# A change to a kernel

A Trainium2 kernel in raw Bass. Each change is traced through the code before it is run; then its result is given, and at the end why.

## The inputs

From the reference program:

~~~python
D_MODEL = 1024
BATCH = 1
SEQ = 256
DEPTH = 2
GRID_W = 64
CTX_LEN = 256
EPS = 1e-6
N_HEADS = 8
Q_LORA = 384
KV_LORA = 256
QK_NOPE = 64
QK_ROPE = 32
V_HEAD = 64
ROPE_BASE = 10000.0
Q_BLOCK = 128
ATTN_SCALE = (QK_NOPE + QK_ROPE) ** -0.5
HY_WIDTH = 512
HY_EMB = 17
HY_FILTER_HIDDEN = 64
HY_DECAY_MIN = -math.log(1e-2) / 1.5
HY_DECAY_MAX = -math.log(1e-2) / 0.3
D_FF = 2816
N_EXPERTS = 8
TOP_K = 2
N_DENSE = (DEPTH + 1) // 2
N_MOE = DEPTH // 2
KV_START = Q_LORA
HY_START = KV_START + KV_LORA + QK_ROPE
GATE_START = HY_START + 3 * HY_WIDTH
IN_COLS = GATE_START + 2 * D_MODEL
DEPTH_2 = 1
CHUNK = 64
LEFT_CHUNKS = 8
BAND = (LEFT_CHUNKS + 1) * CHUNK
ATT_HEADS = 8
ATT_HEAD_DIM = 64
ATT_WIDTH = ATT_HEADS * ATT_HEAD_DIM
MAX_REL = 128
LRU_WIDTH = D_MODEL
LRU_BLOCKS = 16
LRU_BLOCK = LRU_WIDTH // LRU_BLOCKS
CONV_WIDTH = 4
LRU_C = 8.0
N_SUB = 3
PROJ_SIZES = (ATT_WIDTH, ATT_WIDTH, ATT_WIDTH, LRU_WIDTH, LRU_WIDTH, D_MODEL, D_MODEL)
def setup_inputs(seed=0):
    out = dict(first_inputs(seed))
    for name, value in second_inputs(seed + 1).items():
        if name != "x":
            out[name + "_2"] = value
    return out
def setup_inputs(seed=0):
    import zlib
    import numpy as np
    out = dict(_drawn_inputs(seed))
    spreads = {}
    factors = {'ctx': 3.884,
     'norm1_g': 4.102,
     'norm2_g': 16.256,
     'q_norm_g': 8.0,
     'kv_norm_g': 8.0,
     'hy_short_b': 5.704,
     'hy_b1': 5.701,
     'hy_b2': 4.954,
     'hy_freq': 8.0,
     'hy_decay': 5.527,
     'final_g': 7.539,
     'norm_post_2': 8.615,
     'conv_b_2': 3.459,
     'lru_ba_2': 59.457,
     'lru_bx_2': 26.516}
    for name, (base, spread) in spreads.items():
        noise = np.random.default_rng([zlib.crc32(name.encode()), seed]).standard_normal(out[name].shape)
        drawn = base * np.exp(spread * noise) if base else spread * noise
        out[name] = __import__('jax').numpy.asarray(drawn.astype(out[name].dtype))
    for name, factor in factors.items():
        out[name] = (out[name] * factor).astype(out[name].dtype)
    return out
~~~

## The kernel

This version passes the check below. Parts that the changes do not touch are left out, as marked.

~~~python
import math
from contextlib import ExitStack
import numpy as np
import concourse.bass as bass
from concourse import mybir
ALU = mybir.AluOpType
ACT = mybir.ActivationFunctionType
AX = mybir.AxisListType
F32 = mybir.dt.float32
F32R = mybir.dt.float32r
U32 = mybir.dt.uint32
P = 128
D = 1024
S = 256
NC = D // P
# ... lines 16 to 22 left out
DFF = 2816
# ... lines 24 to 34 left out
SLOT = TPS * P
RAW = 11
SPL = 3
# ... lines 38 to 46 left out
HSLOTS = 3 * HALF
# ... lines 48 to 50 left out
GB = DFF // 256
PSLOTS = GB * 4 + 2 * GB
EXTRA = 2 * S // (CAP + 1)
PASSES = NE + EXTRA
def pass_table():
    order = [("X0", 3, "D"), ("X1", 4, "D"), ("S", 5, "A")]
    for b in range(GB):
        order.append((f"GU{b}", b % 3, "D"))
        if b:
            order.append((f"HT{b-1}", 3 + (b - 1) % 2, "D"))
    order += [(f"HT{GB-1}", 3 + (GB - 1) % 2, "D"), ("DA", 6, "A"), ("DB", 7, "D")]
    order += [(f"O{j}", (5, 0, 1, 2)[j], "D") for j in range(4)]
    chunks, ends, step, rank, slot = {}, [], 0, {"A": 0, "D": 0}, 0
    last = {}
    for name, bank, owner in order:
        if name.startswith("GU"):
            for _ in range(3):
                step += 1
                ends.append(step)
        if name == "DA":
            for _ in range(2 * GB - 1):
                step += 1
                ends.append(step)
        step += 1
        if name.startswith("GU") or name == "DB":
            ends.append(step)
        rank[owner] += 1
        chunks[name] = dict(bank=bank, owner=owner, end=step, rank=rank[owner], before=last.get(bank))
        last[bank] = name
    for c in chunks.values():
        c["wraps"] = c["before"] is None
        if c["wraps"]:
            c["before"] = last[c["bank"]]
    assert len(ends) == PSLOTS
    return chunks, ends, step, rank
# ... lines 86 to 102 left out
class Plan:
# ... lines 104 to 134 left out
    def loop(self, name, times):
        assert self.tiles % TPS == 0
        s0 = self.tiles // TPS
        for i in range(SPL if s0 >= SPL else 0):
            assert self.slot_end[s0 - SPL + i] <= self.steps - (3, 1, 0)[i]
        self.caps.append(s0)
        self.loops[name] = dict(slot=s0, chunk=len(self.c), step=self.steps, A=self.rank["A"],
# ... lines 142 to 148 left out
    def passes(self):
        chunks, ends, steps, rank = pass_table()
        assert self.tiles % TPS == 0
        s0 = self.tiles // TPS
        for i in range(SPL):
            assert self.slot_end[s0 - SPL + i] <= self.steps - steps + ends[PSLOTS - SPL + i]
        assert min(self.rank["A"] - rank["A"], self.rank["D"] - rank["D"]) >= 0
        self.caps.append(s0)
        self.moe = dict(slot=s0, step=self.steps, A=self.rank["A"], D=self.rank["D"], chunks=chunks, ends=ends,
                        per=dict(step=steps, **rank))
# ... lines 159 to 161 left out
        for i in range(SPL):
            self.slot_end[s0 + PSLOTS * PASSES - SPL + i] = self.steps - steps + ends[PSLOTS - SPL + i]
        self.tiles += PSLOTS * PASSES * TPS
# ... lines 165 to 181 left out
def attention_order(label, tiles):
    items = [(hp, qt, hh) for hp in range(NH // 2) for qt in range(tiles) for hh in range(2)]
    return items
def make_plan():
    p = Plan()
    def attn(l, tiles):
# ... lines 188 to 197 left out
        if l != "B":
            names = ["S0"] + [x for i in range(n) for x in ([f"S{i+1}"] if i + 1 < n else []) + [f"PT{i}"]]
            first = p[f"{l}.S0"]["rank"]
            for k, x in enumerate(names):
# ... lines 202 to 299 left out
    p.load_at = {key: g for g, key in enumerate(p.order) if key[0] == "mod" or key[1] < p.moe["slot"]}
    assert all(p.load_at[("split", s)] == s + NMOD for s in range(p.moe["slot"] - 3, p.moe["slot"]))
# ... lines 302 to 304 left out
def build(nc, io):
# ... lines 306 to 308 left out
    with ExitStack() as ctx:
# ... lines 310 to 314 left out
        whi = sb("whi", [P, SPL, SLOT], F32R)
        wlo = sb("wlo", [P, SPL, SLOT], F32R)
# ... lines 317 to 333 left out
        M = plan.moe
        per = M["per"]
        PC = M["chunks"]
# ... lines 337 to 347 left out
        hi_ready = sem("hi_ready")
        lo_ready = sem("lo_ready")
        pe_step = sem("pe_step")
# ... lines 351 to 417 left out
        def wait_chunk(eng, name):
            eng.wait_ge(pe_step, plan[name]["end"])
# ... lines 420 to 425 left out
        def rank_of(eng, name, q, prior=False):
            c = PC[name]
            o = c["owner"]
            eng.wait_ge(free_of[o], q * per[o] + (M[o] + c["rank"] - (per[o] if prior else 0)))
        def pass_chunk(eng, name, q):
            eng.wait_ge(pe_step, q * per["step"] + (M["step"] + PC[name]["end"]))
        def pass_bank(name):
            return ps[:, PC[name]["bank"], :]
# ... lines 434 to 445 left out
        def _(sp):
# ... lines 447 to 455 left out
            def emptied(key):
                if key[0] == "mod":
                    sp.wait_ge(pe_step, plan.mod_end[key[1]])
                else:
                    sp.wait_ge(lo_ready, key[1] + 1)
            first = [k for k in plan.order if k in plan.load_at]
            for g, (kind, i) in enumerate(first):
# ... lines 463 to 466 left out
            s0 = M["slot"]
            def load_pass(q, expert):
                with sp.Fori(0, PSLOTS // RAW) as k:
                    for j in range(RAW):
                        sp.wait_ge(lo_ready, q * PSLOTS + k * RAW + (s0 - RAW + j + 1))
                        sp.dma_start(raw[:, (NMOD + s0 + j) % RAW, :],
                                     io["wsplit"][bass.ds(expert * PSLOTS + k * RAW + (s0 + j), 1)]
                                     .rearrange("o p w -> p (o w)")).then_inc(raw_in[(NMOD + s0 + j) % RAW], 16)
            def skip(q):
                for j in range(RAW):
                    r = (NMOD + s0 + j) % RAW
                    sp.wait_ge(raw_in[r], q * (16 * PSLOTS // RAW) + 16 * ((NMOD + s0 + j) // RAW))
                    sp.sem_inc(raw_in[r], 16 * PSLOTS // RAW)
            all_passes(sp, load_pass, skip)
            s1 = s0 + PASSES * PSLOTS
            gone = EXTRA * PSLOTS
            turns = (NSPLIT - s1) // RAW
            with sp.Fori(0, turns) as k:
                for j in range(RAW):
                    sp.wait_ge(lo_ready, k * RAW + (s1 - RAW + j + 1))
# ... lines 487 to 489 left out
            for s in range(s1 + turns * RAW, NSPLIT):
                sp.wait_ge(lo_ready, s - RAW + 1)
# ... lines 492 to 496 left out
        def _(pe):
            st = {"step": 0}
            def step(mm):
                mm.then_inc(pe_step, 1)
# ... lines 501 to 505 left out
            def lin(name, mov, T, norm=None):
                begin(name)
                c = plan[name]
                for i, t in enumerate(range(c["t0"], c["t1"])):
                    s, r = divmod(t, TPS)
                    if i == 0 or r == 0:
                        pe.wait_ge(lo_ready, s + 1)
                    wh = whi[:, s % SPL, r * P:(r + 1) * P]
                    wl = wlo[:, s % SPL, r * P:(r + 1) * P]
                    xh, xl = mov(i)
# ... lines 516 to 518 left out
                    last = t == c["t1"] - 1
                    pe.matmul(o, wh, xh, start=(i == 0), stop=False)
                    pe.matmul(o, wh, xl, start=False, stop=False)
                    mm = pe.matmul(o, wl, xh, start=False, stop=last)
                    if r == TPS - 1 or last:
# ... lines 524 to 561 left out
            def attention(l, tiles, qk, vt, pT, pv_rows, bufs=2):
# ... lines 563 to 576 left out
                def out(i):
                    hp, qt, hh = items[i]
                    o = f"{l}.O{i//2}"
                    if hh == 0:
# ... lines 581 to 583 left out
                    h = 2 * hp + hh
                    for c in range(nk // P):
                        mm = pe.matmul(bank(o)[64 * hh:64 * hh + 64, 0:P], vt[:, c, h * VH:(h + 1) * VH],
                                       pT[:, i % 2, c * P:(c + 1) * P], start=(c == 0), stop=(c == nk // P - 1),
                                       skip_group_check=True, tile_position=(0, 64 * hh))
                    if hh == 1:
# ... lines 590 to 596 left out
                        turn(i)
                    if i >= 1:
                        out(i - 1)
            def feed_forward(name, T, t0):
                L = plan.loops[name]
                for sem_, key in ((act_free, "A"), (dve_free, "D")):
                    pe.wait_ge(sem_, L[key])
                hid_h = view(FF_AT, HALF, T, F32R)
                hid_l = view(FF_AT + HALF * T, HALF, T, F32R)
                with pe.Fori(0, L["times"]) as q:
                    for c in range(HCHUNKS):
                        owner, rank = ("A", c // 2) if c < 2 * HALF and c % 2 == 0 else \
                            ("D", c // 2 if c < 2 * HALF else c - HALF)
                        b = c - BANKS
                        if b < 0:
                            pe.wait_ge(dve_free, q * HD + (L["D"] + 1 + b))
                        elif b < 2 * HALF and b % 2 == 0:
                            pe.wait_ge(act_free, q * HA + (L["A"] + b // 2 + 1))
                        else:
                            pe.wait_ge(dve_free, q * HD + (L["D"] + (b // 2 if b < 2 * HALF else b - HALF) + 1))
                        o = ps[:, (L["chunk"] + c) % BANKS, 0:T]
                        down = c >= 2 * HALF
                        t0_ = c * TPS if not down else 2 * HALF * TPS + (c - 2 * HALF) * HALF
                        nk = HALF if down else NC
                        for i in range(nk):
                            s, r = divmod(t0_ + i, TPS)
                            if i == 0 or r == 0:
                                pe.wait_ge(lo_ready, q * HSLOTS + (L["slot"] + s + 1))
                            if c == 0:
                                pe.wait_ge(nlo_ready, split_at(f"B.pre{name[-1]}", i + 1))
                            if c == 2 * HALF:
                                pe.wait_ge(hidlo_ready, q * HALF + (L["half"] * HALF + i + 1))
                            wh = whi[:, (L["slot"] + s) % SPL, r * P:(r + 1) * P]
                            wl = wlo[:, (L["slot"] + s) % SPL, r * P:(r + 1) * P]
                            xh, xl = (hid_h[:, i, :], hid_l[:, i, :]) if down else \
                                (hH[:, i, t0:t0 + T], hL[:, i, t0:t0 + T])
                            pe.matmul(o, wh, xh, start=(i == 0), stop=False)
                            pe.matmul(o, wh, xl, start=False, stop=False)
                            mm = pe.matmul(o, wl, xh, start=False, stop=(i == nk - 1))
                            if r == TPS - 1 or i == nk - 1:
                                mm.then_inc(pe_step, 1)
                st["step"] = plan[f"{name}.{L['times']-1}.d{NC-1}"]["end"]
            def experts(hrow):
                pe.wait_ge(act_free, M["A"])
                pe.wait_ge(dve_free, M["D"])
                xh, xl = view(4864, NC, P, F32R), view(5888, NC, P, F32R)
                hid32 = view(7424, 2, 256)
                hh, hl = view(7936, 2 * GB, P, F32R), view(10752, 2 * GB, P, F32R)
                sel, selw, selT = view(4096, 2, P), view(4352, 2, P), arena[:, 4608:4864]
                yrow = arena[:, 13568:14592]
                def one(q, expert):
                    def free(name):
                        rank_of(pe, PC[name]["before"], q, PC[name]["wraps"])
# ... lines 650 to 655 stand in the diff
                        for k in range(4):
                            for t in range(2):
                                mm = pe.matmul(pass_bank(f"X{i}")[:, k * P:(k + 1) * P],
                                               hrow[:, t, (4 * i + k) * P:(4 * i + k + 1) * P], sel[:, t, :],
                                               start=(t == 0), stop=(t == 1), skip_group_check=True)
                        mm.then_inc(pe_step, 1)
                    free("S")
                    for t in range(2):
                        mm = pe.transpose(pass_bank("S")[:, t * P:(t + 1) * P], selw[:, t, :], ident)
                    mm.then_inc(pe_step, 1)
                    rank_of(pe, "X1", q)
                    def turn(b):
                        free(f"HT{b}")
                        rank_of(pe, f"GU{b}", q)
                        for j in range(2):
                            mm = pe.transpose(pass_bank(f"HT{b}")[:, j * P:(j + 1) * P],
                                              hid32[:, b % 2, j * P:(j + 1) * P], ident)
# ... lines 673 to 688 stand in the diff
                    free("DA")
                    free("DB")
# ... lines 691 to 705 stand in the diff
                    for j in range(4):
                        free(f"O{j}")
                        for i in range(2):
                            n = 2 * j + i
                            mm = pe.matmul(pass_bank(f"O{j}")[:, i * S:(i + 1) * S], yrow[:, n * P:(n + 1) * P],
                                           selT, start=True, stop=True, skip_group_check=True)
                        mm.then_inc(pe_step, 1)
                def skip(q):
                    pe.wait_ge(pe_step, q * per["step"] + M["step"])
                    pe.sem_inc(pe_step, per["step"])
                all_passes(pe, one, skip)
                st["step"] = M["step"] + PASSES * per["step"]
                pe.wait_ge(act_free, M["A"] + PASSES * per["A"])
                pe.wait_ge(dve_free, M["D"] + PASSES * per["D"])
            pe.wait_ge(cact_ready, 1)
            def filters(stage):
                for l in range(2):
                    W = FILTER_AT[l]
                    if stage == 0:
                        pe.wait_ge(filt_in, 16 * 5 * 2)
                        begin(f"f{l}.a")
                        step(pe.matmul(bank(f"f{l}.a")[0:FH, 0:S], filter_work(l, 0, 64)[0:EMB],
                                       filter_work(l, 128, 256)[0:EMB], start=True, stop=True))
                    if stage == 1:
                        begin(f"f{l}.b")
                        pe.wait_ge(filt_a, 1 + l)
                        step(pe.matmul(bank(f"f{l}.b")[0:FH, 0:S], filter_work(l, 64, 64), filter_work(l, 384, 256),
                                       start=True, stop=True))
                    if stage == 2:
                        pe.wait_ge(filt_a, 5 + l)
                        for t in range(4):
                            begin(f"f{l}.h{t}")
                            w3 = W["w"] + (t % 2) * 512
                            step(pe.matmul(bank(f"f{l}.h{t}"), filter_work(l, 640 + (t // 2) * P, P),
                                           arena[0:FH, w3:w3 + 512], start=True, stop=True))
                    if stage == 3:
                        begin(f"f{l}.sum")
                        pe.wait_ge(filt_d, 7 + l)
                        ab = view(W["w"], 4, 512)
                        for c in range(HYC):
                            for t in range(4):
                                mm = pe.matmul(bank(f"f{l}.sum")[:, c:c + 1], ab[:, t, c * P:(c + 1) * P],
                                               ones[:, 0:1], start=(t == 0), stop=(t == 3))
                        step(mm)
                    if stage == 4:
                        pe.wait_ge(filt_d, 9 + l)
                        Fm = C("F").rearrange("p (t f) -> p t f", t=2)
                        hsum, hdif, h1 = view(W["w"], 2, 512), view(W["w"] + 1024, 2, 512), view(W["h"], 4, 512)
                        for f in range(4):
                            begin(f"f{l}.K{f}")
                            o = bank(f"f{l}.K{f}")
                            src = hsum if f < 2 else hdif
                            for t in range(2):
# ... lines 759 to 770 left out
            for l, q0, T in LAYERS:
# ... lines 772 to 792 left out
                for i in range(4):
                    begin(f"{L}.uv{i}")
                    pe.wait_ge(lo_ready, s + 1)
                    o = bank(f"{L}.uv{i}")
                    for k in range(KVC):
                        wh, wl = (w[:, s % SPL, k * 512:(k + 1) * 512] for w in (whi, wlo))
                        xh, xl = (x[:, k, i * P:(i + 1) * P] for x in (ckvh, ckvl))
                        pe.matmul(o, xh, wh, start=(k == 0), stop=False)
                        pe.matmul(o, xl, wh, start=False, stop=False)
                        mm = pe.matmul(o, xh, wl, start=False, stop=(k == KVC - 1))
# ... lines 803 to 812 left out
                def qk(hp, qt, hh):
                    h = 2 * hp + hh
# ... lines 815 to 911 left out
            for j in range(3):
# ... lines 913 to 915 left out
                else:
# ... lines 917 to 920 left out
                    for k in range(NC):
                        s = plan["B.v0"]["t0"] // TPS + k // 2
                        pe.wait_ge(lo_ready, s + 1)
                        for i in range(2):
                            o = bank(f"B.v{i}")
                            wh, wl = (w[:, s % SPL, (k % 2) * 512:(k % 2 + 1) * 512] for w in (whi, wlo))
                            xh, xl = (x[:, k, S + i * P:S + (i + 1) * P] for x in (hH, hL))
                            pe.matmul(o, xh, wh, start=(k == 0), stop=False)
                            pe.matmul(o, xl, wh, start=False, stop=False)
                            mm = pe.matmul(o, xh, wl, start=False, stop=(k == NC - 1))
# ... lines 931 to 937 left out
                    def qk(hp, qt, hh):
                        nk = (qt + 1) * P
                        r = slice(64 * hh, 64 * hh + 64)
# ... lines 941 to 948 left out
                    for n in range(NC):
                        for i, nm in enumerate(("ra", "rx")):
# ... lines 951 to 968 left out
        def splitter(one):
            st = {"s": 0}
            def ahead(name):
# ... lines 972 to 976 left out
                for s in range(st["s"], min(cap, max(done + SPL, -(-plan.c[c]["t1"] // TPS)))):
# ... lines 978 to 987 left out
        def _(act):
# ... lines 989 to 992 left out
            def split_hi(s):
                g = load_no(s)
                act.wait_ge(raw_in[g % RAW], 16 * (g // RAW + 1))
                if s >= SPL:
                    act.wait_ge(pe_step, plan.slot_end[s - SPL])
                act.activation(whi[:, s % SPL, :], raw[:, g % RAW, :], ACT.Copy).then_inc(hi_ready, 1)
# ... lines 999 to 1063 left out
                    wait_free(act, f"{l}.bh{n-2}")
                evac(f"{l}.gh{n}", lambda o: act.activation(sgh[:, n % 2, :], o[:, 0:T], ACT.Sigmoid))
                ahead(f"{l}.bh{n}")
            def feed_forward(name, T):
                L = plan.loops[name]
                assert st["s"] == L["slot"]
                hid_h = view(FF_AT, HALF, T, F32R)
                sg = view(FF_AT + 2 * HALF * T, 2, T)
                h32 = view(FF_AT + 2 * HALF * T + 2 * T, 2, T)
                ends = [plan.slot_end[L["slot"] + s] - L["step"] for s in range(HSLOTS)]
                steps = ends[-1]
                with act.Fori(0, L["times"]) as q:
                    def hi(s):
                        g = NMOD + L["slot"] + s
                        act.wait_ge(raw_in[g % RAW], q * (16 * HSLOTS // RAW) + 16 * (g // RAW + 1))
                        e = ends[s - SPL] if s >= SPL else ends[HSLOTS + s - SPL] - steps
                        act.wait_ge(pe_step, q * steps + (L["step"] + e))
                        act.activation(whi[:, (L["slot"] + s) % SPL, :], raw[:, g % RAW, :], ACT.Copy)\
                           .then_inc(hi_ready, 1)
                    def silu(f):
                        c = plan.c[L["chunk"] + 2 * f]
                        act.wait_ge(pe_step, q * steps + c["end"])
                        if f >= 2:
                            act.wait_ge(dve_free, q * HD + (L["D"] + f - 1))
                        act.activation(sg[:, f % 2, :], ps[:, (L["chunk"] + 2 * f) % BANKS, 0:T], ACT.Silu)\
                           .then_inc(act_free, 1)
                    def hid_hi(f):
                        act.wait_ge(dve_free, q * HD + (L["D"] + f + 1))
                        act.activation(hid_h[:, f, :], h32[:, f % 2, :], ACT.Copy).then_inc(hidhi_ready, 1)
                    for f in range(HALF):
                        hi(2 * f)
                        hi(2 * f + 1)
                        if f >= 1:
                            silu(f - 1)
                        if f >= 2:
                            hid_hi(f - 2)
                    hi(2 * HALF)
                    silu(HALF - 1)
                    hid_hi(HALF - 2)
                    hi(2 * HALF + 1)
                    hid_hi(HALF - 1)
                    for s in range(2 * HALF + 2, HSLOTS):
                        hi(s)
                st["s"] = L["slot"] + HSLOTS * L["times"]
            def experts():
                xh = view(4864, NC, P, F32R)
                sg = view(6912, 2, 256)
                hh = view(7936, 2 * GB, P, F32R)
                assert st["s"] == M["slot"]
                def one(q, expert):
                    def hi(s):
                        g = NMOD + M["slot"] + s
                        act.wait_ge(raw_in[g % RAW], q * (16 * PSLOTS // RAW) + 16 * (g // RAW + 1))
                        e = M["ends"][s - SPL] if s >= SPL else M["ends"][PSLOTS + s - SPL] - per["step"]
                        act.wait_ge(pe_step, q * per["step"] + (M["step"] + e))
                        act.activation(whi[:, (M["slot"] + s) % SPL, :], raw[:, g % RAW, :], ACT.Copy)\
                           .then_inc(hi_ready, 1)
                    def turned(b):
                        pass_chunk(act, f"HT{b}", q)
                        act.activation(hh[:, 2 * b:2 * b + 2, :], pass_bank(f"HT{b}")[:, 0:2 * P]
                                       .rearrange("p (j t) -> p j t", j=2), ACT.Copy).then_inc(hthi_ready, 1)
                    for s in range(SPL):
                        hi(s)
                    for i in range(2):
                        pass_chunk(act, f"X{i}", q)
                        act.activation(xh[:, 4 * i:4 * i + 4, :], pass_bank(f"X{i}")
                                       .rearrange("p (k t) -> p k t", k=4), ACT.Copy).then_inc(xhi_ready, 1)
                    pass_chunk(act, "S", q)
                    act.activation(arena[:, 4608:4864], pass_bank("S")[:, 0:S], ACT.Copy).then_inc(act_free, 1)
                    for b in range(GB):
                        for s in range(4 * b + 3, 4 * b + 6):
                            hi(s)
                        pass_chunk(act, f"GU{b}", q)
                        if b >= 2:
                            rank_of(act, f"GU{b-2}", q)
                        act.activation(sg[:, b % 2, :], pass_bank(f"GU{b}")[:, 0:256], ACT.Silu).then_inc(silu_ready, 1)
                        hi(4 * b + 6)
                        if b:
                            turned(b - 1)
                    turned(GB - 1)
                    for s in range(4 * GB + 3, PSLOTS):
                        hi(s)
                    pass_chunk(act, "DA", q)
                    act.activation(arena[:, 13568:14080], pass_bank("DA"), ACT.Copy).then_inc(act_free, 1)
                def skip(q):
                    for sem_, n, base in ((hi_ready, PSLOTS, M["slot"]), (xhi_ready, 2, 0), (act_free, per["A"], M["A"]),
                                          (silu_ready, GB, 0), (hthi_ready, GB, 0)):
                        act.wait_ge(sem_, q * n + base)
                        act.sem_inc(sem_, n)
                all_passes(act, one, skip)
                st["s"] = M["slot"] + PASSES * PSLOTS
            act.wait_ge(vec_in, 16)
            act.activation(Vv("c3"), Vv("c3"), ACT.Silu).then_inc(cact_ready, 1)
            act.wait_ge(lam_abs, 1)
            e_lam = small[:, 32:40]
            act.activation(e_lam, e_lam, ACT.Exp).then_inc(lam_exp, 1)
            mods = [0]
            def side():
                b = mods[0]
                if b < NMODB:
                    if b >= 2:
                        wait_chunk(act, f"modT{b-2}")
                    if st["s"]:
                        ahead(f"mod{b}")
                    wait_chunk(act, f"mod{b}")
                    act.activation(modrow[:, b % 2, :], bank(f"mod{b}"), ACT.Copy).then_inc(act_free, 1)
                mods[0] = b + 1
            for b in range(FIRST_MOD + 1):
                side()
                if b < 2:
# ... lines 1174 to 1298 left out
            act.wait_ge(dve_free, M["D"] + PASSES * per["D"])
# ... lines 1300 to 1353 left out
        def _(dve):
# ... lines 1355 to 1359 left out
            def split_lo(s):
                dve.wait_ge(hi_ready, s + 1)
                dve.tensor_tensor(wlo[:, s % SPL, :], raw[:, load_no(s) % RAW, :], whi[:, s % SPL, :].bitcast(F32),
                                  ALU.subtract).then_inc(lo_ready, 1)
            ahead, st = splitter(split_lo)
            def evac(name, *ops):
                ahead(name)
                wait_chunk(dve, name)
                for i, op in enumerate(ops):
# ... lines 1369 to 1372 left out
            def norm(label, dim, T, rst, n_of, src, gain, shift, h32, lo, hi, full=False):
                variance(label, dim, T, rst)
                normalise(label, T, rst, n_of, src, gain, shift, h32, lo, hi, full)
            def variance(label, dim, T, rst):
                evac(label, lambda o: dve.tensor_scalar(rst, o[:, 0:T], 1.0 / dim, EPS, ALU.mult, ALU.add))
            def normalise(label, T, rst, n_of, src, gain, shift, h32, lo, hi, full=False):
# ... lines 1379 to 1382 left out
                def low(n):
                    dve.wait_ge(nhi_ready, split_at(label, n + 1))
                    if shift is None or full:
                        ins = dve.tensor_tensor(lo(n), h32(n), hi(n).bitcast(F32), ALU.subtract)
                    else:
                        for r in range(streams):
                            c = slice(r * S, (r + 1) * S)
                            ins = dve.scalar_tensor_tensor(out=lo(n)[:, c], in0=h32(n)[:, c], scalar=shift(r, n),
                                                           in1=hi(n)[:, c].bitcast(F32), op0=ALU.add, op1=ALU.subtract)
                    ins.then_inc(nlo_ready, 1)
                for n in range(n_of):
# ... lines 1394 to 1404 left out
                    if lo is not None and n:
                        low(n - 1)
                if lo is not None:
# ... lines 1408 to 1422 left out
            def attention(l, tiles, scale, oh, ol):
# ... lines 1424 to 1430 left out
                def maxima(i):
                    hp, qt, hh = items[i]
# ... lines 1433 to 1435 left out
                    if B:
                        if i >= 4:
                            wait_chunk(dve, f"B.PT{i-4}")
                        dve.scalar_tensor_tensor(out=pb[:, i % 4, 0:nk], in0=s, scalar=scale,
                                                 in1=bias[:, qt * NH + 2 * hp + hh, 0:nk], op0=ALU.mult, op1=ALU.add)\
# ... lines 1441 to 1483 left out
            def merge(l, n, T, sga, sgh, mg, tmp, last):
# ... lines 1485 to 1492 left out
                if last:
# ... lines 1494 to 1496 left out
            def merged_low(k, hi, lo, mg):
                dve.wait_ge(mhi_ready, k)
                dve.tensor_tensor(lo, mg, hi.bitcast(F32), ALU.subtract).then_inc(mlo_ready, 1)
            def feed_forward(name, T, gate, acc, streams):
                L = plan.loops[name]
                assert st["s"] == L["slot"]
                sg = view(FF_AT + 2 * HALF * T, 2, T)
                h32 = view(FF_AT + 2 * HALF * T + 2 * T, 2, T)
                steps = plan.slot_end[L["slot"] + HSLOTS - 1] - L["step"]
                def turn(q):
                    def lo(s):
                        g = NMOD + L["slot"] + s
                        dve.wait_ge(hi_ready, q * HSLOTS + (L["slot"] + s + 1))
                        dve.tensor_tensor(wlo[:, (L["slot"] + s) % SPL, :], raw[:, g % RAW, :],
                                          whi[:, (L["slot"] + s) % SPL, :].bitcast(F32), ALU.subtract)\
                           .then_inc(lo_ready, 1)
                    def mul(f):
                        c = plan.c[L["chunk"] + 2 * f + 1]
                        dve.wait_ge(act_free, q * HA + (L["A"] + f + 1))
                        dve.wait_ge(pe_step, q * steps + c["end"])
# ... lines 1517 to 1520 left out
                    for f in range(HALF):
                        lo(2 * f)
                        lo(2 * f + 1)
                        if f >= 1:
                            mul(f - 1)
                    lo(2 * HALF)
                    mul(HALF - 1)
                    nxt = 2 * HALF + 1
                    for n in range(NC):
                        while nxt < min(HSLOTS, 2 * HALF + (HALF * n) // TPS + SPL):
                            lo(nxt)
                            nxt += 1
                        c = plan.c[L["chunk"] + 2 * HALF + n]
                        dve.wait_ge(pe_step, q * steps + c["end"])
# ... lines 1535 to 1543 left out
                st["s"] = L["slot"] + HSLOTS * L["times"]
# ... lines 1545 to 1565 left out
                    link(dve.scalar_tensor_tensor(out=cmb[:, 8 * t:8 * t + 8], in0=top, scalar=small[:, 20 + t:21 + t],
                                                  in1=lg, op0=ALU.mult, op1=ALU.add))
                dve.tensor_copy(small[:, 22:23], small[:, 21:22]).then_inc(comb_ready, 1)
                hrow = arena[:, 2048:4096].rearrange("p (i w) -> p i w", i=4)
                for i in range(4):
                    evac(f"hr{i}", lambda o: dve.tensor_copy(hrow[:, i, :], o))
                cnt = small[:, 24:32]
                evac("pos", lambda o: dve.tensor_copy(before, o[:, 0:16]), lambda o: dve.tensor_copy(cnt, o[:, 16:24]))
                wait_free(dve, "pos")
                link(dve.scalar_tensor_tensor(out=before, in0=before, scalar=1.0, in1=chosen, op0=ALU.add, op1=ALU.mult))
                p3 = ptab[:, 0:NE, :].rearrange("p e t -> p t e")
                w3 = wtab[:, 0:NE, :].rearrange("p e t -> p t e")
                b3, c3 = (v.rearrange("p (t e) -> p t e", t=2) for v in (before, cmb))
                dve.tensor_scalar(p3, b3, -1.0, None, ALU.add)
                link(dve.tensor_copy(w3, c3))
                over, upto = cnt, small[:, 32:40]
                link(dve.tensor_scalar(over, cnt, float(CAP), None, ALU.is_gt))
                link(dve.tensor_tensor_scan(upto, ones[:, 0:NE], over, 0.0, ALU.mult, ALU.add))
                link(dve.tensor_tensor(upto, upto, over, ALU.subtract))
                for j in range(EXTRA):
                    one = picks[:, 8 * j:8 * j + 8]
                    ins = dve.scalar_tensor_tensor(out=one, in0=upto, scalar=float(j), in1=over, op0=ALU.is_equal,
                                                   op1=ALU.mult)
                link(ins)
                for j in range(EXTRA):
                    one = picks[:, 8 * j:8 * j + 8]
                    dve.tensor_tensor(picked[:, j, 0, :], one, C("iota"), ALU.mult)
                    for t in range(2):
                        dve.tensor_tensor(picked[:, j, 1 + t, :], before[:, 8 * t:8 * t + 8], one, ALU.mult)
                        ins = dve.tensor_tensor(picked[:, j, 3 + t, :], cmb[:, 8 * t:8 * t + 8], one, ALU.mult)
                link(ins)
                for j in range(EXTRA):
                    dve.tensor_reduce(etab[:, 4 + j:5 + j], picks[:, 8 * j:8 * j + 8], AX.X, ALU.add)
                    dve.tensor_reduce(etab[:, j:j + 1], picked[:, j, 0:1, :], AX.X, ALU.add)
                    dve.tensor_reduce(ptab[:, NE + j, :], picked[:, j, 1:3, :], AX.X, ALU.add)
                    ins = dve.tensor_reduce(wtab[:, NE + j, :], picked[:, j, 3:5, :], AX.X, ALU.add)
                link(ins)
                link(dve.tensor_scalar(ptab[:, NE:PASSES, :], ptab[:, NE:PASSES, :], -1.0 - CAP, None, ALU.add))
                dve.tensor_copy(passes_i[0:1, :], etab[0:1, :]).then_inc(table_ready, 1)
            ptab = arena[:, 14848:14848 + 2 * PASSES].rearrange("p (q t) -> p q t", t=2)
            wtab = arena[:, 14912:14912 + 2 * PASSES].rearrange("p (q t) -> p q t", t=2)
            etab, picks = arena[:, 14976:14984], arena[:, 14984:14984 + 8 * EXTRA]
            picked = arena[:, 15104:15104 + 40 * EXTRA].rearrange("p (j v e) -> p j v e", v=5, e=NE)
            def experts():
                xh, xlo = view(4864, NC, P, F32R), view(5888, NC, P, F32R)
                sg, hid32 = view(6912, 2, 256), view(7424, 2, 256)
                hh, hl = view(7936, 2 * GB, P, F32R), view(10752, 2 * GB, P, F32R)
                sel, selw = view(4096, 2, P), view(4352, 2, P)
                places = arena[:, 14720:14848]
                assert st["s"] == M["slot"]
                dve.wait_ge(rt_in, 16)
                def one(q, expert):
# ... lines 1618 to 1623 stand in the diff
                        dve.wait_ge(hthi_ready, q * GB + (b + 1))
                        dve.tensor_tensor(hl[:, 2 * b:2 * b + 2, :], pass_bank(f"HT{b}")[:, 0:2 * P]
                                          .rearrange("p (j t) -> p j t", j=2), hh[:, 2 * b:2 * b + 2, :].bitcast(F32),
                                          ALU.subtract).then_inc(dve_free, 1)
                    for t in range(2):
                        place = arena[:, bass.ds(q * 2 + (14848 + t), 1)]
                        weight = arena[:, bass.ds(q * 2 + (14912 + t), 1)]
                        dve.tensor_scalar(sel[:, t, :], places, place, None, ALU.is_equal)
                        ins = dve.tensor_scalar(selw[:, t, :], places, place, weight, ALU.is_equal, ALU.mult)
                    ins.then_inc(sel_ready, 1)
                    for s in range(SPL):
                        lo(s)
                    for i in range(2):
                        dve.wait_ge(xhi_ready, q * 2 + (i + 1))
                        dve.tensor_tensor(xlo[:, 4 * i:4 * i + 4, :],
                                          pass_bank(f"X{i}").rearrange("p (k t) -> p k t", k=4),
                                          xh[:, 4 * i:4 * i + 4, :].bitcast(F32), ALU.subtract).then_inc(dve_free, 1)
                    for b in range(GB):
                        for s in range(4 * b + 3, 4 * b + 6):
                            lo(s)
                        dve.wait_ge(silu_ready, q * GB + (b + 1))
                        dve.tensor_tensor(hid32[:, b % 2, :], sg[:, b % 2, :], pass_bank(f"GU{b}")[:, 256:512],
                                          ALU.mult).then_inc(dve_free, 1)
                        lo(4 * b + 6)
                        if b:
                            turned(b - 1)
                    turned(GB - 1)
                    for s in range(4 * GB + 3, PSLOTS):
                        lo(s)
                    pass_chunk(dve, "DB", q)
                    dve.tensor_copy(arena[:, 14080:14592], pass_bank("DB")).then_inc(dve_free, 1)
                    for j in range(4):
                        pass_chunk(dve, f"O{j}", q)
                        for i in range(2):
                            n = 2 * j + i
                            xv = xs[:, n, S:2 * S]
                            ins = dve.scalar_tensor_tensor(out=xv, in0=pass_bank(f"O{j}")[:, i * S:(i + 1) * S],
                                                           scalar=mod_at(48 + 40 + n, 1), in1=xv, op0=ALU.mult,
                                                           op1=ALU.add)
                        ins.then_inc(dve_free, 1)
                def skip(q):
                    for sem_, n, base in ((lo_ready, PSLOTS, M["slot"]), (sel_ready, 1, 0),
                                          (dve_free, per["D"], M["D"])):
                        dve.wait_ge(sem_, q * n + base)
                        dve.sem_inc(sem_, n)
                all_passes(dve, one, skip)
                st["s"] = M["slot"] + PASSES * PSLOTS
            mods = [0]
            def side():
                b = mods[0] - 1
                if 0 <= b < NMODB:
                    if st["s"]:
                        ahead(f"modT{b}")
                    wait_chunk(dve, f"modT{b}")
                    o = bank(f"modT{b}").rearrange("p (q j r) -> p q r j", q=4, j=4)
                    dve.tensor_reduce(modT[:, 4 * b:4 * b + 4, :], o[:, :, 0:3, :], AX.X, ALU.add).then_inc(dve_free, 1)
                mods[0] += 1
            def add_bias(name, col, n, rs, at=0):
                wait_free(dve, f"modT{(col + n - 1) // 4}")
                for r in rs:
                    m = modT[:, col:col + n, r]
                    ins = dve.tensor_tensor(m, m, Vv(name, at, at + n), ALU.add)
                link(ins)
            def scale_vector(i, col, r, g):
                link(dve.scalar_tensor_tensor(out=dv[:, i, :], in0=modT[:, col:col + NC, r], scalar=1.0, in1=g,
                                              op0=ALU.add, op1=ALU.mult))
            def softplus():
                dve.wait_ge(lam_exp, 1)
                link(dve.tensor_scalar(a, e, 2.0, None, ALU.add))
                link(dve.reciprocal(a, a))
                link(dve.tensor_tensor(a, a, e, ALU.mult))
                link(dve.tensor_tensor(s2, a, a, ALU.mult))
# ... lines 1696 to 1912 left out
            dve.wait_ge(dve_free, M["D"] + PASSES * per["D"])
            xl = lambda n: xs[:, n, S:2 * S]
            norm("final", D, S, arena[:, 4096:4096 + S], NC, xl, lambda r, n: Vv("fg", n, n + 1), None, xl, None, None)
            fh = view(0, NC, S)
            for j in range(3):
                norm(f"B.pre{j}", D, S, arena[:, 4096:4096 + S], NC, xl, lambda r, n: dv[:, 7 + j, n:n + 1],
# ... lines 1919 to 1985 left out
                for n in range(NC):
                    link(dve.scalar_tensor_tensor(out=t32[:, n, :], in0=fh[:, n, :], scalar=dv[:, 10 + j, n:n + 1],
                                                  in1=rst, op0=ALU.mult, op1=ALU.mult))
                    dve.tensor_tensor(xl(n), xl(n), t32[:, n, :], ALU.add).then_inc(norm_ready, 1)
# ... lines 1990 to 2070 left out
def _lay_out(i):
# ... lines 2072 to 2084 left out
    for l in range(2):
# ... lines 2086 to 2104 left out
        else:
            for e in range(NE):
                g, u = (f(n)[0, e].reshape(NC, P, GB, 2, P).transpose(2, 0, 3, 1, 4)
# ... lines 2108 to 2159 left out
    for r, n in enumerate(("c_ctx", "c", "c_2")):
# ... lines 2161 to 2167 left out
    for j, n in enumerate(("lru_wa_2", "lru_wx_2")):
# ... lines 2169 to 2190 left out
~~~

## The check

Each version is built for the chip and then run in the instruction-level simulator with its race detector on. The run must end, and the outputs must be finite and agree with the reference within bounds. A version can fail by a data race, a semaphore race, a deadlock, NaN or inf, wrong values, a read of memory that it has not written, or a refusal by the build. The simulator fills memory that was never written with NaN and refuses most reads of bytes that still belong to an earlier tile. The race detector takes semaphore waits and drains, with what follows from them, as order. Queue order serves between TensorE's matmuls and transposes, except in the row-tile case below; on another engine it does not order a compute instruction's write after an earlier compute instruction's read, whatever the distance. It also counts as data races, when nothing orders them, two engines on one PSUM bank and 32-partition quadrant, reads included; two matmuls from different row tiles of one tiling mode into one bank and quadrant; and two Pool instructions in which different Q7 cores both read or both write the same 16 partitions, the cores being counted from each operand's start partition. A wait on an engine's compute instruction covers its earlier compute instructions. Most reads of SBUF or PSUM bytes last written under another tensor's name are refused, padding included.

## Change 1, to the kernel above

~~~diff
--- before.py
+++ after.py
@@ -650,6 +650,9 @@
                     def weights(s):
                         pe.wait_ge(lo_ready, q * PSLOTS + (M["slot"] + s + 1))
                         return (M["slot"] + s) % SPL
+                    def high(s):
+                        pe.wait_ge(hi_ready, q * PSLOTS + (M["slot"] + s + 1))
+                        return (M["slot"] + s) % SPL
                     pe.wait_ge(sel_ready, q + 1)
                     for i in range(2):
                         free(f"X{i}")
@@ -673,16 +676,24 @@
                         mm.then_inc(pe_step, 1)
                     for b in range(GB):
                         free(f"GU{b}")
-                        for k in range(NC):
-                            if k % 2 == 0:
-                                r = weights(4 * b + k // 2)
-                            wh, wl = (w[:, r, (k % 2) * 512:(k % 2 + 1) * 512] for w in (whi, wlo))
-                            o = pass_bank(f"GU{b}")
-                            pe.matmul(o, xh[:, k, :], wh, start=(k == 0), stop=False)
-                            pe.matmul(o, xl[:, k, :], wh, start=False, stop=False)
-                            mm = pe.matmul(o, xh[:, k, :], wl, start=False, stop=(k == NC - 1))
-                            if k % 2:
-                                mm.then_inc(pe_step, 1)
+                        o = pass_bank(f"GU{b}")
+                        def low_product(i, last):
+                            r = weights(4 * b + i)
+                            for k in (2 * i, 2 * i + 1):
+                                mm = pe.matmul(o, xh[:, k, :], wlo[:, r, (k % 2) * 512:(k % 2 + 1) * 512],
+                                               start=False, stop=(last and k % 2 == 1))
+                            return mm
+                        for i in range(4):
+                            r = high(4 * b + i)
+                            for k in (2 * i, 2 * i + 1):
+                                wh = whi[:, r, (k % 2) * 512:(k % 2 + 1) * 512]
+                                pe.matmul(o, xh[:, k, :], wh, start=(k == 0), stop=False)
+                                mm = pe.matmul(o, xl[:, k, :], wh, start=False, stop=False)
+                            if i:
+                                mm = low_product(i - 1, False)
+                            if i == 3:
+                                mm = low_product(3, True)
+                            mm.then_inc(pe_step, 1)
                         if b:
                             turn(b - 1)
                     turn(GB - 1)
@@ -691,15 +702,21 @@
                     for f in range(2 * GB):
                         if f % 2 == 0:
                             rank_of(pe, f"HT{f//2}", q)
-                        r = weights(4 * GB + f)
+                        r = high(4 * GB + f)
                         for j, name in enumerate(("DA", "DB")):
-                            wh, wl = (w[:, r, j * 512:(j + 1) * 512] for w in (whi, wlo))
-                            o = pass_bank(name)
-                            pe.matmul(o, hh[:, f, :], wh, start=(f == 0), stop=False)
-                            pe.matmul(o, hl[:, f, :], wh, start=False, stop=False)
-                            mm = pe.matmul(o, hh[:, f, :], wl, start=False, stop=(f == 2 * GB - 1))
-                            if j or f == 2 * GB - 1:
-                                mm.then_inc(pe_step, 1)
+                            wh = whi[:, r, j * 512:(j + 1) * 512]
+                            pe.matmul(pass_bank(name), hh[:, f, :], wh, start=(f == 0), stop=False)
+                            mm = pe.matmul(pass_bank(name), hl[:, f, :], wh, start=False, stop=False)
+                        last = f == 2 * GB - 1
+                        for g in ([f - 1] if f else []) + ([f] if last else []):
+                            r = weights(4 * GB + g)
+                            for j, name in enumerate(("DA", "DB")):
+                                mm = pe.matmul(pass_bank(name), hh[:, g, :], wlo[:, r, j * 512:(j + 1) * 512],
+                                               start=False, stop=(g == f))
+                                if g == f:
+                                    mm.then_inc(pe_step, 1)
+                        if not last:
+                            mm.then_inc(pe_step, 1)
                     rank_of(pe, "S", q)
                     rank_of(pe, "DA", q)
                     rank_of(pe, "DB", q)
@@ -1618,6 +1635,8 @@
                     def lo(s):
                         r = (M["slot"] + s) % SPL
                         dve.wait_ge(hi_ready, q * PSLOTS + (M["slot"] + s + 1))
+                        e = M["ends"][s + 1 - SPL] if s >= SPL - 1 else M["ends"][PSLOTS + s + 1 - SPL] - per["step"]
+                        dve.wait_ge(pe_step, q * per["step"] + (M["step"] + e))
                         dve.tensor_tensor(wlo[:, r, :], raw[:, (NMOD + M["slot"] + s) % RAW, :],
                                           whi[:, r, :].bitcast(F32), ALU.subtract).then_inc(lo_ready, 1)
                     def turned(b):
~~~

### Trace

1. Hunks in diff order.
 - PE, `high(s)`: a new helper that waits on `hi_ready` and returns the ring slot.
 - PE, gate/up loop: products with `whi` are issued after `high`. Products with `wlo` are issued one slot later through `low_product`. Bank `GU{b}` is 0, 1 or 2, and `pe_step` rises by one per slot.
 - PE, down loop: the same delay for banks 6 and 7 (`DA`, `DB`), over 22 slots.
 - DVE, `lo(s)`: a new wait on `pe_step` at `ends[s + 1 - SPL]`, or at the previous pass's entry for small s. It guards `wlo`, 3 slots.

2. Constants. GB = 2816 // 256 = 11 and PSLOTS = 44 + 22 = 66, a multiple of SPL = 3 and of RAW = 11. `pass_table` orders X0, X1, S, GU0, ... Steps are X0 = 1, X1 = 2, S = 3. For GU0, three steps are appended to `ends` (4, 5, 6) and then its end, 7. So `ends[0]` = 4, `ends[1]` = 5, `ends[2]` = 6 and `ends[3]` = 7.

3. Do the PE increments in gate/up still match the table? For i = 0 the increment sits on the `xl` product. For i = 1 and 2 it sits on the low product of i - 1. For i = 3 `mm` is overwritten by `low_product(3, True)`, and one increment follows. That is four per block, as the table has. `start` is set only at k = 0, and `stop` only on the last low product of slot 3. `low_product` is called inside its own iteration of b, so its late use of `o` and `b` is sound. Counts agree.

4. Down increments. For f = 0..20 there is one each on the last `mm`. At f = 21 the loop over g = 20, 21 increments only when g == f, once for DA and once for DB. The total is 23. The table has 21 + DA 1 + DB 1 = 23. The chunk end for DA falls on the last DA product. Counts agree, and low products of f = 20 are included before the end.

5. What does `ends[s]` now mean? Inside a gate/up block, `ends[4b+i]` for i < 3 says that `whi` of slot 4b+i and `wlo` of slot 4b+i-1 have been consumed. So `wlo` of slot s-3 is free at `ends[s-2]`, which is exactly `ends[s + 1 - SPL]`. The new DVE wait protects `wlo` from the delayed PE reads.

6. Is that wait reachable in the order that DVE runs? DVE's `one` first makes `sel` and `selw`, then `for s in range(SPL): lo(s)`, and only then the X0 and X1 subtractions that increment `dve_free`.
 - s = 0: `s >= SPL - 1` is 0 >= 2, false. The entry is `ends[64] - per["step"]`, a step of the previous pass. For q = 0 it lies below `M["step"]`, and PE has passed it.
 - s = 1: false. The entry is `ends[65] - per["step"]`, also before this pass's X0.
 - s = 2: 2 >= 2 is true. The entry is `ends[0]` = 4, so DVE waits for `pe_step` >= q * per + M["step"] + 4, the first gate/up step of this same pass.

7. Can PE reach step 4 while DVE stands in `lo(2)`? On PE, after `pe.wait_ge(sel_ready, q + 1)`, X0 (step 1), X1 (step 2) and S (step 3) can be issued. Their `free` waits look at the previous pass, or at pre-loop values for q = 0. Next on PE is `rank_of(pe, "X1", q)`, printed before `turn` and the gate/up loop. X1's owner is D and its rank is 2, so with `prior=False` PE waits for `dve_free` >= q * per["D"] + M["D"] + 2. Those two increments are on DVE's X0 and X1 subtractions, which come after `lo(2)` in DVE's stream.

8. Could another increment of `dve_free` rescue it? The base at pass entry is `M["D"]`. In `skip`, DVE itself waits for that base and adds a whole pass, but only when a pass is skipped. No other engine's printed pass code increments `dve_free`; ACT increments `act_free`. DVE does not get past its wait, so PE stays at 3 steps into the pass, and the value 4 never comes.

9. Does ACT break the cycle? ACT runs `hi(0)` to `hi(2)` against entries 63 to 65 of the previous pass, then copies X0, X1 and S to SBUF, and stops at `hi(3)`, which waits for `ends[0]` = 4 as well. It never increments `pe_step`. The cycle DVE `lo(2)` → PE gate/up step 0 → PE wait on X1 → DVE X1 subtraction is closed, in every executed pass beginning with q = 0. The lines of `all_passes` are left out, but its skip branch supplies no step inside an executed pass.

10. Would the old code also have met this? The old `lo(s)` waited on `hi_ready` alone, and `hi(2)` waits for `ends[65] - per["step"]`, an earlier-pass step. The cycle is new with the added wait.

11. Remaining place: `whi`. ACT's `hi(s)` still waits for `ends[s - SPL]`. For s = 4b+3 that step now carries only `high(4b)`, and not PE's wait on `lo_ready` for slot 4b. DVE's `lo(4b)` reads `whi` of the same ring slot. The `raw_in` wait reaches only `lo` of 11 slots before. ACT's wait on GU{b-2} covers DVE up to lo(4b-3). So ACT's overwrite has no printed order after that read: a data race. For b = 0 it needs `hi(3)`, which waits for the step that never comes, so the race is not reached.

12. Remaining place: later waits of `lo`. `lo(46)` waits for `ends[44]`, down step f = 0. PE needs HT10 issued, with hid32(10) done before `lo(46)`, and `HT0` evacuated long before. No second cycle appears there. `lo(65)` waits for f = 19, which needs only `lo` up to 62.

13. New operands: all matmuls read F32R ring slots in SBUF and write the same PSUM banks as before. Nothing new in legality or space.

14. Ranking. The cycle in the first expert pass is certain on every schedule and stops PE, ACT and DVE before any gate/up product. The unordered `whi` overwrite lies behind it. The forecast is a deadlock at `lo(2)` of pass 0.

Verdict before the run: it deadlocks (chance of passing: 2 in 100).

### Result

The version deadlocked.

~~~text
DeadlockException: Deadlock detected!
simulate(): machine quiescent with 8 timeline(s) still parked — deadlock:
  Core 0: PE waits for DVE, DVE waits for PE.
  The program has branches, so an instruction said to be still to come may never run.
  Core 0: PE is stuck at I-7759 (RegisterAlu, just before kernel.py:690): dve_free (Sem115) is 248 and must be >= 250. DVE I-19359 (TensorTensor, kernel.py:1657) would add 1, but comes 2 instructions after I-19355, where DVE is stuck; 159 more instructions would add to it.
  Core 0: DVE is stuck at I-19355 (TensorTensor, kernel.py:1640): pe_step (Sem113) is 648 and must be >= 649. PE I-7738 (Matmult, kernel.py:661) adds 1 on each pass of its loop, and PE is stuck in that loop at I-7759; 394 more instructions would add to it.
  Core 0: ACT is stuck at I-15091 (Activation, kernel.py:1136): pe_step (Sem113) is 648 and must be >= 649. PE I-7738 (Matmult, kernel.py:661) adds 1 on each pass of its loop, and PE is stuck in that loop at I-7759; 394 more instructions would add to it.
  Core 0: PL is stuck at I-21980 (TensorTensor, kernel.py:2020): hidhi_ready (Sem149) is 22 and must be >= 23. ACT I-16133 (Activation, kernel.py:1109) would add 1, but comes 460 instructions after I-15091, where ACT is stuck; 21 more instructions would add to it.
  Core 0: SP is stuck at I-22098 (FusedRegOps, just before kernel.py:472): lo_ready (Sem112) is 178 and must be >= 179. DVE I-19341 (TensorTens
~~~

## Trying a fix

Steps 6 to 9 found the printed fault: `pe_step` 648 against 649 is `lo(2)` waiting for `ends[0]`, and `dve_free` 248 against 250 is PE waiting for both X subtractions. The bound must be `ends[65]` of the pass before. Step 11's `whi` race, now reachable, needs ACT's wait on `lo(s - SPL)`.

~~~diff
--- before.py
+++ after.py
@@ -1132,4 +1132,5 @@
                         g = NMOD + M["slot"] + s
                         act.wait_ge(raw_in[g % RAW], q * (16 * PSLOTS // RAW) + 16 * (g // RAW + 1))
+                        act.wait_ge(lo_ready, q * PSLOTS + (M["slot"] + s - SPL + 1))
                         e = M["ends"][s - SPL] if s >= SPL else M["ends"][PSLOTS + s - SPL] - per["step"]
                         act.wait_ge(pe_step, q * per["step"] + (M["step"] + e))
@@ -1636,5 +1637,6 @@
                         r = (M["slot"] + s) % SPL
                         dve.wait_ge(hi_ready, q * PSLOTS + (M["slot"] + s + 1))
-                        e = M["ends"][s + 1 - SPL] if s >= SPL - 1 else M["ends"][PSLOTS + s + 1 - SPL] - per["step"]
+                        e = M["ends"][s + 1 - SPL] if s >= SPL else \
+                            M["ends"][min(PSLOTS + s + 1 - SPL, PSLOTS - 1)] - per["step"]
                         dve.wait_ge(pe_step, q * per["step"] + (M["step"] + e))
                         dve.tensor_tensor(wlo[:, r, :], raw[:, (NMOD + M["slot"] + s) % RAW, :],
~~~

`lo(2)` now needs only the previous pass's last low products, so DVE reaches both X subtractions. ACT's new wait orders each `whi` overwrite after DVE's read. The risk is a new cycle: for b of at least 1 `hi(4b+5)` needs `lo(4b+2)`, which needs `ends[4b]`, whose PE work uses, of the weight slots, only `hi(4b)` and earlier parts. The down slots close likewise, and counts stay unchanged. Left-out code and the race detector leave some doubt. Chance of passing: 88 in 100.

The patched version passed the check.

The run confirms that the bound of `lo(2)` ends the deadlock. It does not test the `lo_ready` wait alone, and the patched version was not run on a chip. The patch cures both faults; ACT can no longer run ahead of `lo(s - SPL)`. "The bound must be `ends[65]`" says too much: in every pass `lo(2)` waits for `hi(2)`, which itself waits for that step, so `lo(2)` needs no `pe_step` wait of its own. The race was "now reachable" only for b of at least 1.

## Why change 1 failed

Each engine's stream is in order, so a wait must not need an increment that stands behind it in a cycle of streams. This comes from the code. Before the change, PE took a slot's low product within that slot's step, and `hi(s)` waited for the step of slot s - SPL before `lo(s)` could start, so `wlo` needed no wait of its own.

For `whi` the rule is that an overwrite must be ordered after every engine's read. PE's `weights` wait used to put `lo(s - SPL)` before `ends[s - SPL]`; with `high`, that is lost for most slots.

A chip would hang too, since the cycle is in the semaphore waits themselves (not run).

The trace in hindsight. The forecast was right. Steps 6 and 7 decided it, and the message confirms them.

Step 11 is false in "ACT's wait on GU{b-2} covers DVE up to lo(4b-3)" as the bound: that `rank_of` is issued after `hi(4b+3)`. The earlier `pass_chunk` on `GU{b-1}` already covers up to `lo(4b-1)`, because PE's last low product there waits for slot 4b-1. For b of at least 1 `lo(4b)` stays uncovered, so the step's hazard stands there, though the deadlock hid it (not run).

For b = 0 the step is wrong: PE's `rank_of(pe, "X1", q)` stands before step 4 and covers `lo(0)`, which DVE runs before its X1 subtraction, so `hi(3)` is ordered after that read. The patched version does not have the hazard: `act.wait_ge(lo_ready, q * PSLOTS + (M["slot"] + s - SPL + 1))` orders the read before the overwrite.

Step 9 touches the left-out `all_passes`; the message settles that doubt.

To carry over. When a wait is added to a ring writer because the consumer now reads later, run the first slots of a pass by hand: check that the awaited step does not itself need work which the waiting engine issues only afterwards. Check also whether a step that used to imply another engine's read still does.
